# A change to a kernel

A Trainium2 kernel in Tile. Each change is traced through the code before it is run; then its result is given, and at the end why.

## The inputs

From the reference program:

~~~python
D_MODEL = 1024
BATCH = 1
SEQ = 1024
DEPTH = 1
DEC_BATCH = 1
DEC_SEQ = 32
PAST_LEN = 128
CHUNK = 64
SSM_WIDTH = 256
SSM_GROUP = 16
SSM_GROUPS = SSM_WIDTH // SSM_GROUP
SSM_STATE = 64
SGU_WIDTH = 256
SGU_CHUNK = 128
SGU_GROUPS = 4
SGU_GROUP_DIM = SGU_WIDTH // SGU_GROUPS
SB_HEADS = 8
SB_HEAD_DIM = 64
SB_WIDTH = SB_HEADS * SB_HEAD_DIM
SB_BLOCK = 128
N_BRANCH = 3
FFN_HIDDEN = ((8 * D_MODEL + 3 * 256 - 1) // (3 * 256)) * 256
IN_WIDTH = SSM_WIDTH + 2 * SGU_WIDTH + 3 * SB_WIDTH + N_BRANCH * D_MODEL
IN_SPLITS = (SSM_WIDTH,
             SSM_WIDTH + SGU_WIDTH,
             SSM_WIDTH + 2 * SGU_WIDTH,
             SSM_WIDTH + 2 * SGU_WIDTH + SB_WIDTH,
             SSM_WIDTH + 2 * SGU_WIDTH + 2 * SB_WIDTH,
             SSM_WIDTH + 2 * SGU_WIDTH + 3 * SB_WIDTH)
EPS = 1e-6
kernel_name = "hybrid_stream_s5_gmlp_stickbreak_step"
~~~

The reference program's inputs, by name, type and shape:

~~~text
x_prompt: float32 [1, 1024, 1024]
x_sample: float32 [1, 32, 1024]
state_ssm_re: float32 [1, 1, 16, 64]
state_ssm_im: float32 [1, 1, 16, 64]
cache_sb_k: float32 [1, 1, 8, 128, 64]
cache_sb_v: float32 [1, 1, 8, 128, 64]
norm_mix: float32 [1, 1024]
w_in: float32 [1, 1024, 5376]
ssm_a_re: float32 [1, 16, 64]
ssm_a_im: float32 [1, 16, 64]
ssm_b_re: float32 [1, 16, 64, 16]
ssm_b_im: float32 [1, 16, 64, 16]
ssm_c_re: float32 [1, 16, 16, 64]
ssm_c_im: float32 [1, 16, 16, 64]
ssm_d: float32 [1, 256]
ssm_log_dt: float32 [1, 16]
ssm_w_glu: float32 [1, 256, 512]
sgu_norm: float32 [1, 256]
sgu_w: float32 [1, 4, 128, 128]
sgu_b: float32 [1, 4, 128]
w_branch_a: float32 [1, 256, 1024]
w_branch_b: float32 [1, 256, 1024]
w_branch_c: float32 [1, 512, 1024]
w_out: float32 [1, 1024, 1024]
norm_ffn: float32 [1, 1024]
w_gate_up: float32 [1, 1024, 5632]
w_down: float32 [1, 2816, 1024]
norm_final: float32 [1024]
~~~

## The kernel

This version passes the check below. Parts that the changes do not touch are left out, as marked.

~~~python
import math
from contextlib import ExitStack
import concourse.bass as bass
import concourse.tile as tile
from concourse import mybir
from concourse._compat import with_exitstack
from concourse.masks import make_identity
F32 = mybir.dt.float32
F32R = mybir.dt.float32r
BF16 = mybir.dt.bfloat16
I32 = mybir.dt.int32
AF = mybir.ActivationFunctionType
OP = mybir.AluOpType
TP, TS = 1024, 32
T = TP + TS
DM = 1024
KT = DM // 128
NA = 512
NB = T - NA
HALF = (NA, NB)
CHUNKS = ((0, 0, 512, 0), (1, 0, 272, 512), (1, 272, 272, 784))
BLOCKS = tuple((128 * b, 128, b // 4, 128 * (b % 4)) for b in range(8)) + ((1024, 32, 1, 512),)
NH = 8
FF = 2816
EPS = 1e-6
NP = 134
PI2 = 2.0 * math.pi
def dram_bcast(ap, n, off=0):
    return bass.AP(tensor=ap.tensor, offset=ap.offset + off, ap=[[0, 128], [1, n]])
def cmul(eng, t1, t2, dr, di, ar, ai, br, bi):
    eng.tensor_mul(t1, ar, br)
    eng.tensor_mul(t2, ai, bi)
    eng.tensor_sub(dr, t1, t2)
    eng.tensor_mul(t1, ar, bi)
    eng.tensor_mul(t2, ai, br)
    eng.tensor_add(di, t1, t2)
@with_exitstack
def trunk_kernel(ctx: ExitStack, tc: tile.TileContext,
# ... lines 39 to 45 left out
    v, g, s, pe, sp = nc.vector, nc.gpsimd, nc.scalar, nc.tensor, nc.sync
    PSUM, DRAM = bass.MemoryType.PSUM, bass.MemoryType.DRAM
    def pool(name, bufs=1, space=None):
        if space is DRAM:
            return tc.tile_pool(name=name, bufs=bufs, space=space)
        if space is not None:
            return tc.tile_pool(name=name, bufs=bufs, space=space, reuse_waits="tile")
        return tc.tile_pool(name=name, bufs=bufs, reuse_waits="tile")
    consts = ctx.enter_context(pool("consts"))
    dram = ctx.enter_context(pool("dram", 1, DRAM))
    ring = ctx.enter_context(pool("ring", 4))
    hx = ctx.enter_context(pool("hx", 4))
    xp, xs = x_prompt[0], x_sample[0]
    win = w_in[0].rearrange("(k p) c -> p k c", p=128)
    def x_rows(b):
        return xp[128 * b:128 * b + 128] if b < 8 else xs
    q_d = [dram.tile([2, 2, 64, T], F32, name=f"q_d{i}") for i in range(4)]
    k_d = [dram.tile([2, 2, 64, T], F32, name=f"k_d{i}") for i in range(4)]
    v_d = [dram.tile([TP, 256], F32, name=f"v_d{i}") for i in range(4)]
    vs_d = dram.tile([32, 512], F32, name="vs_d")
    us_d = dram.tile([256, 8, NP], F32, name="us_d")
    ys_d = dram.tile([256, 8, NP], F32, name="ys_d")
    AHEAD = (7, 0)
    LATER, SOONER = 4000, 1000
    sig_d = [[[dram.tile([128, HALF[h]], F32, name=f"sig_d{h}_{m}_{br}") for br in range(3)] for m in range(AHEAD[h])]
             for h in range(2)]
    y_d = [[dram.tile([2, 128, HALF[h]], F32, name=f"y_d{k}_{h}") for h in range(2)] for k in range(8)]
    ident = consts.tile([128, 128], F32, name="ident")
    make_identity(nc, ident)
    identb = consts.tile([128, 128], BF16, name="identb")
    v.tensor_copy(identb, ident)
    maskb = consts.tile([128, 128], BF16, name="maskb")
    v.memset(maskb, 0.0)
    g.affine_select(maskb, maskb, pattern=[[-1, 128]], base=0, channel_multiplier=1,
                    compare_op=OP.is_gt, fill=-1e30)
    def split_weights(src, hi=None, lo=None):
        wh = hi if hi is not None else ring.tile([128, 1024], F32R, name="wh")
        wl = lo if lo is not None else ring.tile([128, 1024], F32R, name="wl")
        raw = ring.tile([128, 1024], F32, name="raw", bufs=2)
        o = 0
        for a in src if isinstance(src, list) else [src]:
            if len(a.shape) == 3:
                n = a.shape[1] * a.shape[2]
                sp.dma_start(raw[:, o:o + n].rearrange("p (a b) -> p a b", b=a.shape[2]), a)
                o += n
            else:
                sp.dma_start(raw, a)
        s.activation(wh, raw, AF.Copy)
        g.tensor_sub(wl, raw, wh.bitcast(F32))
        return wh, wl
    def fm_unit(src, c0):
        return [a.rearrange("p (k c) -> p k c", c=128) for a in split_weights(src[:, :, c0:c0 + 128])]
    def tm_units(src, c0):
        us = [split_weights(src[:, 4 * i:4 * i + 4, c0:c0 + 256]) for i in range(2)]
        return [[a.rearrange("p (k c) -> p k c", c=256) for a in u] for u in us]
    def tm_sample(ps, xt2, us):
        for k in range(KT):
            for e in range(2):
                pe.matmul(ps, xt2[:, k, :], us[k // 4][e][:, k % 4], start=(k == 0 and e == 0), stop=(k == KT - 1 and e == 1))
    def add_pair(dst, ps, tmp):
        s.activation(tmp, ps[32:64], AF.Copy)
        v.tensor_add(dst, ps[0:32], tmp)
    def tm_dense(ps, xt, off, rows, us):
        for k in range(KT):
            mm3(ps, xt[0][:, k, off:off + rows], xt[1][:, k, off:off + rows],
                us[k // 4][0][:, k % 4], us[k // 4][1][:, k % 4], k == 0, k == KT - 1)
    def mm3(ps, ah, al, bh, bl, start, stop):
        pe.matmul(ps, ah, bh, start=start, stop=False)
        pe.matmul(ps, ah, bl, start=False, stop=False)
        pe.matmul(ps, al, bh, start=False, stop=stop)
    def fm_dense(ps, unit, xt, o, n, k0=0, nk=KT):
        for k in range(nk):
            mm3(ps, unit[0][:, k0 + k], unit[1][:, k0 + k], xt[0][:, k0 + k, o:o + n], xt[1][:, k0 + k, o:o + n],
                k == 0, k == nk - 1)
    def fm_steps(ps, unit, xt, o, n):
        for k in range(KT):
            mm3(ps, unit[0][:, k], unit[1][:, k], xt[0][:, k, o:o + n], xt[1][:, k, o:o + n], k == 0, k == KT - 1)
            yield 3 * n / 2400.0
    def rstd_of(wk, ss, rows, more=EPS):
        m = wk.tile([128, 4], F32, name="rs_m", bufs=2)
# ... lines 126 to 136 left out
    def rms_rstd(wk, src, rows):
        ss = wk.tile([128, 1], F32, name="rs_ss", bufs=2)
        junk = wk.tile([128, 1024], F32, name="junk", bufs=1)
        s.activation(junk[0:rows], src, AF.Square, scale=1.0 / 32, accum_out=ss[0:rows])
        return rstd_of(wk, ss[0:rows], rows)
    def norm_T(wk, psp, tag, src, dst, gb, rows, hl, off, pair=None):
        r = rms_rstd(wk, src, rows)
        v.scalar_tensor_tensor(dst, src, r, gb[0:rows], op0=OP.mult, op1=OP.mult)
        for q in range(2):
            pt = psp.tile([128, 512], F32, name="ptn", tag=tag, bufs=2)
            for e in range(4):
                k = 4 * q + e
                pe.transpose(pt[:, 128 * e:128 * e + rows], dst[:, 128 * k:128 * k + 128], ident[0:rows, 0:rows])
            pv = pt.rearrange("p (a b) -> p a b", b=128)[:, :, 0:rows]
            hi = hl[0][:, 4 * q:4 * q + 4, off:off + rows]
            s.activation(hi, pv, AF.Copy)
            lo = hl[1][:, 4 * q:4 * q + 4, off:off + rows]
            v.tensor_sub(lo, pv, hi.bitcast(F32))
            if pair is not None:
                g.tensor_copy(pair[:, 4 * q:4 * q + 4, 0:32], hi.bitcast(F32))
                g.tensor_copy(pair[:, 4 * q:4 * q + 4, 32:64], lo.bitcast(F32))
    def half_tile(p, name, tag, dt=F32R):
        return p.tile([128, 8, NB], dt, name=name, tag=tag)
    xn = [(half_tile(hx, f"xnh{h}", "hx"), half_tile(hx, f"xnl{h}", "hx")) for h in range(2)]
    with ExitStack() as ph1:
        ps1 = ph1.enter_context(pool("ps1", 2, PSUM))
        qk = ph1.enter_context(pool("qk", 1))
        kk = ph1.enter_context(pool("kk", 1))
        sam = ph1.enter_context(pool("sam", 1))
        def ps_tile(tag):
            return ps1.tile([128, 512], F32, name="p_" + tag, tag=tag)
        QS = sam.tile([128, 4, 128], F32, name="QS")
        KS = sam.tile([128, 4, 160], F32, name="KS")
        xn2 = sam.tile([128, 8, 64], F32R, name="xn2")
        g.memset(QS, 0.0)
        v_units = []
        with pool("p0", 1) as p0:
            gmix = p0.tile([128, 1024], F32, name="gmix")
            for b in (0, 1, 2, 3, 4, 5, 8, 6, 7):
                t0, rows, h, off = BLOCKS[b]
                xt = p0.tile([128, 1024], F32, name="xt", bufs=3)
                sp.dma_start(xt[0:rows], x_rows(b))
                if b == 0:
                    sp.dma_start(gmix, dram_bcast(norm_mix, 1024))
                if b < 2:
                    v_units.append(tm_units(win, 1792 + 256 * b))
                xg = p0.tile([128, 1024], F32, name="xg", bufs=2)
                norm_T(p0, ps1, "t", xt[0:rows], xg[0:rows], gmix, rows, xn[h], off, xn2 if b == 8 else None)
        def v_dense(wk):
            us = v_units
            for b, hc in [(b, hc) for b in range(6) for hc in range(2)] + [(b, hc) for hc in range(2) for b in (8, 6, 7)]:
                t0, rows, h, off = BLOCKS[b]
                if b == 8:
                    ps = ps_tile("d")[0:64, 0:256]
                    tm_sample(ps, xn2, us[hc])
                    vs = wk.tile([32, 256], F32, name="v32", bufs=2)
                    add_pair(vs, ps, vs)
                    sp.dma_start(sb_v_s[0, 0, 4 * hc:4 * hc + 4].rearrange("h t d -> t h d"),
                                 vs.rearrange("t (h d) -> t h d", d=64))
                    sp.dma_start(vs_d[:, 256 * hc:256 * hc + 256], vs)
                    continue
                ps = ps_tile("d")[0:rows, 0:256]
                tm_dense(ps, xn[h], off, rows, us[hc])
                tc.cur_priority -= SOONER
                v32 = wk.tile([128, 256], F32, name="v32", bufs=2)
                s.activation(v32, ps, AF.Copy)
                sp.dma_start(sb_v_p[0, 0, 4 * hc:4 * hc + 4, t0:t0 + 128].rearrange("h t d -> t h d"),
                             v32.rearrange("t (h d) -> t h d", d=64))
                vc = wk.tile([128, 4, 128], F32R, name="vc", bufs=2)
                v4 = v32.rearrange("p (h d) -> p h d", d=64)
                for e in range(2):
                    o = 64 * e
                    hi = vc[:, e::2, o:o + 64]
                    s.activation(hi, v4[:, e::2, :], AF.Copy)
                    v.tensor_sub(vc[:, e::2, 64 - o:128 - o], v4[:, e::2, :], hi.bitcast(F32))
                for i in range(2):
                    sp.dma_start(v_d[2 * hc + i][t0:t0 + 128, :],
                                 vc[:, 2 * i:2 * i + 2].rearrange("p a b -> p (a b)").bitcast(F32))
                tc.cur_priority += SOONER
        def qk_dense(wk, hp):
            k32 = kk.tile([128, T], F32, name="k32", bufs=1)
            def k_out(q):
                pt = ps_tile("av")
                if q == 4:
                    pe.transpose(pt[0:32, 0:128], k32[:, TP:T], ident)
                    kts = kk.tile([32, 128], F32, name="kts", tag="kt", bufs=3)
                    s.activation(kts, pt[0:32, 0:128], AF.Copy)
                    sp.dma_start(sb_k_s[0, 0, 2 * hp:2 * hp + 2].rearrange("h t d -> t h d"),
                                 kts.rearrange("t (h d) -> t h d", d=64))
                    return
                for e in range(2):
                    b = 2 * q + e
                    pe.transpose(pt[:, 128 * e:128 * e + 128], k32[:, 128 * b:128 * b + 128], ident)
                kt = kk.tile([128, 2, 128], F32, name="kt", bufs=3)
                s.activation(kt, pt[:, 0:256].rearrange("p (a b) -> p a b", b=128), AF.Copy)
                for h2 in range(2):
                    sp.dma_start(sb_k_p[0, 0, 2 * hp + h2, 256 * q:256 * q + 256].rearrange("(b t) d -> t b d", t=128),
                                 kt[:, :, 64 * h2:64 * h2 + 64])
            rest = []
            for which in (1, 0):
                unit = fm_unit(win, 768 + 512 * which + 128 * hp)
                dst = (q_d, k_d)[which][hp]
                for h, o, n, t0 in CHUNKS:
                    ps = ps_tile("d")[:, 0:n]
                    for i, c in enumerate(fm_steps(ps, unit, xn[h], o, n)):
                        yield c
                        if i in (3, 7) and rest and not which:
                            k_out(rest.pop(0))
                            yield 0.22
                    tc.cur_priority -= SOONER
                    qe = wk.tile([128, 2, 512], F32R, name="qe", bufs=2)
                    s.activation(qe[:, 0, 0:n], ps, AF.Copy)
                    full = k32[:, t0:t0 + n] if which else ps
                    if which:
                        s.activation(full, ps, AF.Copy)
                    v.tensor_sub(qe[:, 1, 0:n], full, qe[:, 0, 0:n].bitcast(F32))
                    for h2 in range(2):
                        sp.dma_start(dst[h2].rearrange("l d t -> d l t")[:, :, t0:t0 + n],
                                     qe[64 * h2:64 * h2 + 64, :, 0:n].bitcast(F32))
                    tc.cur_priority += SOONER
                    if not which and t0 + n == T:
                        for h2 in range(2):
                            r = slice(64 * h2, 64 * h2 + 64)
                            c = 32 * hp
                            v.tensor_copy(QS[r, hp, c:c + 32], full[r, n - 32:n])
                if which:
                    v.tensor_copy(KS[:, hp, 128:160], k32[:, TP:T])
                    rest = list(range(5))
        def sgu_consts(wk):
            WT = wk.tile([128, 4, 128], F32, name="WT")
            BB = wk.tile([128, 2, 128], F32, name="BB")
            gs = wk.tile([128, 256], F32, name="gs")
            sp.dma_start(gs, dram_bcast(sgu_norm, 256))
            sp.dma_start(WT, sgu_w[0].rearrange("g t s -> t g s"))
            for h2 in range(2):
                sp.dma_start(BB[64 * h2:64 * h2 + 64],
                             bass.AP(tensor=sgu_b.tensor, offset=sgu_b.offset + 128 * h2, ap=[[0, 64], [256, 2], [1, 128]]))
            return WT, BB, gs
        def sgu(wk, WT, BB, gs):
# ... lines 276 to 281 left out
            VN = wk.tile([128, 9, 256], F32, name="VN")
            us = tm_units(win, 512)
            for b, (t0, rows, h, off) in enumerate(BLOCKS):
                st = wk.tile([128, 2], F32, name="st", bufs=2)
                sm, ss = st[0:rows, 0:1], st[0:rows, 1:2]
                vb = wk.tile([128, 256], F32, name="vb", bufs=2)
                if b == 8:
                    ps = ps_tile("d")[0:64, 0:256]
                    tm_sample(ps, xn2, us)
                    add_pair(vb[0:32], ps, wk.tile([32, 256], F32, name="jk", bufs=1))
# ... lines 292 to 298 left out
                jk = wk.tile([128, 256], F32, name="jk", bufs=1)
# ... lines 300 to 304 left out
            for ft in range(2):
                UB = wk.tile([128, T], F32, name="UB", bufs=1)
# ... lines 307 to 311 left out
                for q in range(3):
# ... lines 313 to 323 left out
                    yt = wk.tile([128, 512], F32, name="yt", bufs=2)
# ... lines 325 to 330 left out
                    yo = wk.tile([128, 2, 512], F32R, name="yo", bufs=2)
# ... lines 332 to 336 left out
        def s5_setup(pl, keep):
            rows = pl.tile([128, 128], F32, name="rows")
# ... lines 339 to 341 left out
            lt = pl.tile([40, 2], F32, name="lt")
# ... lines 343 to 346 left out
            sm = pl.tile([128, 46, 8], F32, name="sm")
            s0 = keep.tile([128, 2, 8], F32, name="s0")
# ... lines 349 to 352 left out
            def new():
                cnt[0] += 1
                return sm[:, cnt[0] - 1, :]
            dt, t, mag, ang, k, r, x2, sn, cs = [new() for _ in range(9)]
            ex = [new() for _ in range(3)]
            def exp(dst, src):
                kf, rr, ki = ex
                v.tensor_scalar(rr, src, 88.0, -87.0, op0=OP.min, op1=OP.max)
# ... lines 361 to 402 left out
            def renorm(xr, xi):
                v.tensor_mul(t1, xr, xr)
                v.tensor_mul(t2, xi, xi)
                v.tensor_add(t1, t1, t2)
                v.tensor_scalar(t1, t1, -0.5, 1.5, op0=OP.mult, op1=OP.add)
                v.tensor_mul(xr, xr, t1)
                v.tensor_mul(xi, xi, t1)
            renorm(cs, sn)
            Pr = pl.tile([128, 8, 9], F32, name="Pr")
            Pi = pl.tile([128, 8, 9], F32, name="Pi")
# ... lines 413 to 416 left out
            te = pl.tile([128, 2, 8, 64], F32, name="te")
            def double(xr, xi, w):
                br, bi = [a[:, :, w:w + 1].to_broadcast([128, 8, w]) for a in (xr, xi)]
                cmul(v, te[:, 0, :, 0:w], te[:, 1, :, 0:w], xr[:, :, w + 1:2 * w + 1], xi[:, :, w + 1:2 * w + 1],
                     xr[:, :, 1:w + 1], xi[:, :, 1:w + 1], br, bi)
# ... lines 422 to 427 left out
            R8 = keep.tile([128, 8, NP], F32, name="R8")
# ... lines 429 to 431 left out
            Er = keep.tile([128, 8, NP], F32, name="Er")
            Ei = keep.tile([128, 8, NP], F32, name="Ei")
# ... lines 434 to 465 left out
            braw = pl.tile([128, 2, 8, 16], F32, name="braw")
            for n, b in enumerate((ssm_b_re, ssm_b_im)):
                sp.dma_start(braw[:, n], bass.AP(tensor=b.tensor, offset=b.offset, ap=[[16, 128], [2048, 8], [1, 16]]))
            Br = pl.tile([128, 8, 16], F32, name="Br")
            Bi = pl.tile([128, 8, 16], F32, name="Bi")
            tb = pl.tile([128, 2, 8, 16], F32, name="tb")
            fb = [a[:, :, None].to_broadcast([128, 8, 16]) for a in (fr, fi)]
            cmul(v, tb[:, 0], tb[:, 1], Br, Bi, braw[:, 0], braw[:, 1], fb[0], fb[1])
            big = pl.tile([128, 2, 8, 8, 16], F32, name="big")
            tg = pl.tile([128, 2, 4, 9, 16], F32, name="tg")
# ... lines 476 to 480 left out
            BT = keep.tile([128, 2, 8, 128], F32, name="BT")
# ... lines 482 to 487 left out
            craw = pl.tile([128, 2, 128], F32, name="craw")
# ... lines 489 to 495 left out
            CT = pl.tile([128, 2, 8, 16], F32, name="CT")
            v.tensor_copy(CT, pt[:, 0:256].rearrange("p (n a b) -> p n a b", n=2, b=16))
            CAr = keep.tile([128, 8, 9, 16], F32, name="CAr")
            CAi = keep.tile([128, 8, 9, 16], F32, name="CAi")
# ... lines 500 to 504 left out
            Bd = pl.tile([128, 2, 8, 32], F32, name="Bd", tag="te")
# ... lines 506 to 510 left out
            KK = pl.tile([32, 8, 128], F32, name="KK", tag="big")
# ... lines 512 to 520 left out
            dc = pl.tile([32, 8], F32, name="dc")
            dr = pl.tile([8, 32], F32, name="dr")
# ... lines 523 to 526 left out
            eye = pl.tile([32, 16], F32, name="eye")
            v.tensor_add(eye, ident[0:32, 0:16], ident[0:32, 16:32])
            td = pl.tile([32, 8, 16], F32, name="td")
            v.tensor_mul(td, eye[:, None, :].to_broadcast([32, 8, 16]), dc[:, :, None].to_broadcast([32, 8, 16]))
            v.tensor_add(KK[:, :, 0:16], KK[:, :, 0:16], td)
            D = keep.tile([128, 16, 128], F32, name="D")
# ... lines 533 to 537 left out
        def ua_dense(wk):
            for ft in range(2):
                unit = fm_unit(win, 128 * ft)
                ua = wk.tile([128, 8, NP], F32, name="ua", tag="s5b", bufs=4)
# ... lines 542 to 552 left out
        def s5_main(pl, S):
            U = pl.tile([128, 16, NP], F32, name="U", tag="s5b", bufs=4)
# ... lines 555 to 557 left out
            V = pl.tile([128, 2, 8, NP], F32, name="V", tag="s5b", bufs=4)
# ... lines 559 to 565 left out
            W = pl.tile([128, 2, 8, NP], F32, name="W", tag="s5b", bufs=4)
            X = V
            Q = pl.tile([128, 2, 8, NP], F32, name="Q", tag="s5b", bufs=4)
# ... lines 569 to 584 left out
            Z = W
            cmul(v, Q[:, 0], Q[:, 1], Z[:, 0], Z[:, 1], Er, Ei, X[:, 0], X[:, 1])
            fin = pl.tile([128, 4, 8], F32, name="fin")
# ... lines 588 to 592 left out
            fo = pl.tile([32, 128], F32, name="fo", tag="sgl", bufs=1)
# ... lines 594 to 597 left out
            Y = Q.rearrange("p a b n -> p (a b) n")
            G = X.rearrange("p a b n -> p (a b) n")
# ... lines 600 to 613 left out
            gw = pl.tile([128, 2, 1024], F32R, name="gw", tag="s5b", bufs=4)
# ... lines 615 to 625 left out
            yh = pl.tile([128, 2, 8 * NP], F32R, name="yh", tag="s5b", bufs=4)
            yl = pl.tile([128, 2, 8 * NP], F32R, name="yl", tag="s5b", bufs=4)
# ... lines 628 to 631 left out
            za = pl.tile([128, 2, T], F32, name="za", tag="s5b", bufs=4)
            for c in range(4):
                for m in range(2):
                    pz = []
                    for e in range(2):
                        ps = ps_tile("av")[:, 0:n]
                        mt = 128 * (m + 2 * e)
                        fill(1.3)
                        for k in range(2):
                            mm3(ps, wh[:, k, mt:mt + 128], wl[:, k, mt:mt + 128],
                                yh[:, k, n * c:n * c + n], yl[:, k, n * c:n * c + n], k == 0, k == 1)
                        pz.append(ps)
                    sg = pl.tile([128, 2 * NP], F32, name="sgl", bufs=1)
                    s.activation(sg, pz[1], AF.Sigmoid)
                    p3 = pz[0].rearrange("p (j n) -> p j n", n=NP)
                    s3 = sg.rearrange("p (j n) -> p j n", n=NP)
                    for lo, cnt, base in ((0, 128, 0), (129, 4, TP)):
                        dst = za[:, m, base:base + 8 * cnt].rearrange("p (n j) -> p j n", j=8)[:, 2 * c:2 * c + 2, :]
                        v.tensor_mul(dst, p3[:, :, lo:lo + cnt], s3[:, :, lo:lo + cnt])
            for m in range(2):
                yo = pl.tile([128, 2, T], F32R, name="yoa", tag="s5b", bufs=4)
                s.activation(yo[:, 0], za[:, m], AF.Copy)
                v.tensor_sub(yo[:, 1], za[:, m], yo[:, 0].bitcast(F32))
                for h in range(2):
                    sp.dma_start(y_d[m][h].rearrange("l p t -> p l t"), yo[:, :, NA * h:NA * h + HALF[h]].bitcast(F32))
        def attention(at, qk_tasks):
            cnt = [0]
            def load_head(hp, h2):
                kt = at.tile([128, TP], F32R, name="kst", bufs=2)
                sp.dma_start(kt.bitcast(F32), k_d[hp][h2].rearrange("l d t -> (l d) t")[:, 0:TP])
                vt = at.tile([128, 8, 128], F32R, name="vt", bufs=2)
                sp.dma_start(vt.bitcast(F32), v_d[hp].rearrange("(sb s) c -> s sb c", s=128)[:, :, 128 * h2:128 * h2 + 128])
                return kt, vt
            heads = {}
            ck = sample_past(at)
            diags = [[at.tile([128, 512], F32R, name=f"wd{i}{e}") for e in range(2)] for i in range(2)]
            for d in diags:
                for a in d:
                    g.tensor_scalar(a[:, 0:128], ident, 0.0, None, op0=OP.mult)
            def stage_a(hp, tp, h2):
                if (hp, h2) not in heads:
                    heads[hp, h2] = load_head(hp, h2)
                kst = heads[hp, h2][0]
                q2 = at.tile([128, 2, 256], F32R, name="q2", bufs=3)
                for e in range(2):
                    sp.dma_start(q2[64 * e:64 * e + 64].bitcast(F32),
                                 q_d[hp][h2].rearrange("l d t -> d l t")[:, :, 256 * tp:256 * tp + 256])
                ws = []
                for tt in range(2):
                    i = 2 * tp + tt
                    n = 128 * (i + 1)
                    cs = ((0, max(n, 256)),) if n <= 512 else (((0, 384), (384, 256)) if n == 640 else
                                                             ((0, 384), (384, 384)) if n == 768 else
                                                             ((0, 512), (512, n - 512)))
                    sg = at.tile([128, 1024], F32, name="sg", bufs=4)
                    om = at.tile([128, 1025], F32, name="om", bufs=3)
                    g.memset(om[:, n:n + 1], 1.0)
                    for c0, w in cs:
                        z = ps_tile("z")
                        last = c0 + w >= n
                        pe.matmul(z[:, 0:w], q2[:, 0, 128 * tt:128 * tt + 128], kst[:, c0:c0 + w], start=True, stop=False)
                        pe.matmul(z[:, 0:w], q2[:, 1, 128 * tt:128 * tt + 128], kst[:, c0:c0 + w], start=False, stop=not last)
                        if last:
                            d0 = n - 128 - c0
                            pe.matmul(z[:, d0:d0 + 128], identb, maskb, start=False, stop=True)
                        e = min(w, n - c0)
                        s.activation(om[:, c0:c0 + e], z[:, 0:e], AF.Sigmoid, scale=-0.125)
                        s.activation(sg[:, c0:c0 + e], z[:, 0:e], AF.Sigmoid, scale=0.125)
                    rev = om[:, 0:n][:, ::-1]
                    v.tensor_tensor_scan(rev, rev, rev, 1.0, op0=OP.mult, op1=OP.bypass)
                    v.tensor_mul(sg[:, 0:n], sg[:, 0:n], om[:, 1:n + 1])
                    ws.append(sg)
                    yield ws, 2 * n / 2400.0 + 0.06
            def stage_b(hp, tp, h2, ws):
                vt = heads[hp, h2][1]
                av = ps_tile("av")[:, 0:256]
                hl = {}
                def turn(p):
                    pt = ps_tile("t")
                    diag = p == tp
                    for e in range(4):
                        if diag and e == 0:
                            continue
                        sb, tt = 2 * p + 1 - e // 2, e % 2
                        pe.transpose(pt[:, 128 * e:128 * e + 128], ws[tt][:, 128 * sb:128 * sb + 128], ident)
                    lo = 128 if diag else 0
                    if diag:
                        wh, wl = diags[cnt[0] % 2]
                        cnt[0] += 1
                    else:
                        wh = at.tile([128, 512], F32R, name="wth", bufs=2)
                        wl = at.tile([128, 512], F32R, name="wtl", bufs=2)
                    s.activation(wh[:, lo:512], pt[:, lo:512], AF.Copy)
                    v.tensor_sub(wl[:, lo:512], pt[:, lo:512], wh[:, lo:512].bitcast(F32))
                    hl[p] = wh, wl
                def apply(p):
                    wh, wl = hl.pop(p)
                    for i in range(2):
                        lhs = vt[:, 2 * p + 1 - i, :]
                        pe.matmul(av, lhs, wh[:, 256 * i:256 * i + 256], start=(p == 0 and i == 0), stop=False)
                        pe.matmul(av, lhs, wl[:, 256 * i:256 * i + 256], start=False, stop=(p == tp and i == 1))
                for p in range(tp + 1):
                    turn(p)
                    yield 0.44
                    if p:
                        apply(p - 1)
                        yield 0.44
                apply(tp)
                a, b = slice(64 * h2, 64 * h2 + 64), slice(64 - 64 * h2, 128 - 64 * h2)
                yo = at.tile([128, 2, 256], F32R, name="yo", bufs=1)
                ty = yo[:, 1].bitcast(F32)
                s.activation(ty[a], av[b], AF.Copy)
                v.tensor_add(ty[a], av[a], ty[a])
                s.activation(yo[a, 0], ty[a], AF.Copy)
                v.tensor_sub(yo[a, 1], ty[a], yo[a, 0].bitcast(F32))
                o = 256 * (tp % 2)
                sp.dma_start(y_d[4 + hp][tp // 2].rearrange("l p t -> p l t")[a, :, o:o + 256], yo[a].bitcast(F32))
                yield 0.44
            units = [(hp, 3 - tp if 2 * hp + h2 == 7 else tp, h2) for hp in range(4) for h2 in range(2) for tp in range(4)]
            ratio = 0.7
            def run_a(u):
                for ws, c in stage_a(*u):
                    fill(ratio * c)
                return ws
            ws = run_a(units[0])
            for i, u in enumerate(units):
                nxt, done = None, True
                if i + 1 < len(units):
                    if (units[i + 1][0], 0) not in heads:
                        finish(qk_tasks[units[i + 1][0]])
                    nxt = stage_a(*units[i + 1])
                    done = False
                for c in stage_b(*u, ws):
                    fill(ratio * c)
                    if not done:
                        try:
                            wn, c = next(nxt)
                            fill(ratio * c)
                        except StopIteration:
                            done = True
                if not done:
                    for wn, c in nxt:
                        fill(ratio * c)
                if nxt is not None:
                    ws = wn
                if i == 30:
                    sample_attention(at, ck)
        def sample_past(wk):
            ck = wk.tile([128, 8, 64], F32, name="ck")
            sp.dma_start(ck, cache_sb_k[0, 0].rearrange("h s d -> s h d"))
            return ck
        def sample_attention(wk, ck):
            pt = ps_tile("t")
            for hp in range(4):
                pe.transpose(pt[:, 128 * hp:128 * hp + 128], ck[:, 2 * hp:2 * hp + 2].rearrange("p a b -> p (a b)"), ident)
            s.activation(KS[:, :, 0:128], pt.rearrange("p (a b) -> p a b", b=128), AF.Copy)
            cv = wk.tile([128, 1024], F32, name="cv", tag="kst", bufs=2)
            CV = cv[:, 0:512].rearrange("p (h d) -> p h d", d=64)
            VS = cv[0:32, 512:1024]
            sp.dma_start(CV, cache_sb_v[0, 0].rearrange("h s d -> s h d"))
            sp.dma_start(VS, vs_d)
            po = ps_tile("av")
            for gr in range(2):
                z = ps_tile("z")
                for e in range(4):
                    hp, r = e, slice(64 * gr, 64 * gr + 64)
                    pe.matmul(z[:, 0:160], QS[r, hp, :], KS[r, hp, :], start=(e == 0), stop=(e == 3))
                sg = wk.tile([128, 1024], F32, name="sgs", tag="sg", bufs=4)[:, 0:160]
                om = wk.tile([128, 1025], F32, name="oms", tag="om", bufs=3)[:, 0:161]
                s.activation(sg, z[:, 0:160], AF.Sigmoid, scale=0.125)
                s.activation(om[:, 0:160], z[:, 0:160], AF.Sigmoid, scale=-0.125)
                v.memset(om[:, 160:161], 1.0)
                for e in range(4):
                    for a, fill in ((sg, 0.0), (om, 1.0)):
                        d = a[32 * e:32 * e + 32, 128:160]
                        g.affine_select(d, d, pattern=[[-1, 32]], base=0, channel_multiplier=1,
                                        compare_op=OP.is_gt, fill=fill)
                rev = om[:, 0:160][:, ::-1]
                v.tensor_tensor_scan(rev, rev, rev, 1.0, op0=OP.mult, op1=OP.bypass)
                v.tensor_mul(sg, sg, om[:, 1:161])
                pt = ps_tile("t")
                pe.transpose(pt[:, 0:128], sg[:, 0:128], ident)
                pe.transpose(pt[0:32, 128:256], sg[:, 128:160], ident)
                wt = wk.tile([128, 512], F32, name="wts", tag="wtl", bufs=2)
                v.tensor_copy(wt[:, 0:128], pt[:, 0:128])
                v.tensor_copy(wt[0:32, 128:256], pt[0:32, 128:256])
                for e in range(4):
                    h = 2 * e + gr
                    o = po[64 * gr:64 * gr + 64, 32 * e:32 * e + 32]
                    pe.matmul(o, CV[:, h, :], wt[:, 32 * e:32 * e + 32], start=True, stop=False)
                    pe.matmul(o, VS[:, 64 * h:64 * h + 64], wt[0:32, 128 + 32 * e:160 + 32 * e], start=False, stop=True)
            yo = wk.tile([128, 2, 256], F32R, name="yos", tag="yo", bufs=1)[:, :, 0:128]
            v.tensor_copy(yo[:, 0], po[:, 0:128])
            v.tensor_sub(yo[:, 1], po[:, 0:128], yo[:, 0].bitcast(F32))
            for hp in range(4):
                sp.dma_start(y_d[4 + hp][1].rearrange("l p t -> p l t")[:, :, 512:544],
                             yo[:, :, 32 * hp:32 * hp + 32].bitcast(F32))
        def gate_ahead(wk, half, m):
            for br in range(3):
                unit = fm_unit(win, 2304 + 1024 * br + 128 * m)
                for h, o, n, t0 in CHUNKS:
                    if h != half:
                        continue
                    ps = ps_tile("d")[:, 0:n]
                    yield from fm_steps(ps, unit, xn[h], o, n)
                    sg = wk.tile([128, 512], F32, name="sga", tag="qe", bufs=2)[:, 0:n]
                    s.activation(sg, ps, AF.Sigmoid)
                    sp.dma_start(sig_d[half][m][br][:, o:o + n], sg)
        tasks = []
        credit = [0.0]
        low = [0]
        def fill(us):
            credit[0] += us
            tc.cur_priority += low[0]
            fill_(us)
            tc.cur_priority -= low[0]
        def fill_(us):
            while tasks and credit[0] > 0:
                try:
                    credit[0] -= next(tasks[0])
                except StopIteration:
                    tasks.pop(0)
        def finish(task):
            while task in tasks:
                fill(1.0)
# ... lines 857 to 859 left out
        with pool("s5k", 1) as s5k:
            sgc = sgu_consts(s5k)
            with pool("s5t", 1) as s5t, pool("pv", 1) as pv:
                S = s5_setup(s5t, s5k)
# ... lines 864 to 866 left out
            low[0] = LATER
            with pool("sgu", 1) as sg:
                sgu(sg, *sgc)
            with pool("s5m", 1) as s5m:
                ua_dense(s5m)
                s5_main(s5m, S)
        with pool("at", 1) as at:
            attention(at, qk_tasks)
        while tasks:
            fill(1.0)
    late = ctx.enter_context(pool("late", 1))
    hy = ctx.enter_context(pool("hy", 4))
    ps2 = ctx.enter_context(pool("ps2", 6, PSUM))
    hS = late.tile([32, 1024], F32, name="hS")
    mt2 = late.tile([128, 8, 64], F32R, name="mt2")
    gb = late.tile([128, 1024], F32, name="gb", tag="g", bufs=1)
    def ps_any():
        return ps2.tile([128, 512], F32, name="p2", tag="p2")
    H = [None, None]
    def h_rows(b):
        return H[b // 4][:, b % 4, :] if b < 8 else hS
    def load_h(half, after):
        H[half] = hx.tile([128, 4, 1024], F32, name=f"h{half}", tag="hx")
        v.tensor_copy(H[half][:, 0, 0:1], after[:, 0:1])
        sp.dma_start(H[half], xp[NA * half:NA * half + NA].rearrange("(b t) c -> t b c", t=128))
        if half:
            sp.dma_start(hS, xs)
    def gates(half, wk):
# ... lines 895 to 902 left out
        def gate(m):
            sig = []
            for br in range(3):
                sg = wk.tile([128, NB], F32, name="sgg", bufs=6)
# ... lines 907 to 919 left out
        for i, m in enumerate(order):
# ... lines 921 to 923 left out
            acc = wk.tile([128, NB], F32, name="acc", bufs=2)
# ... lines 925 to 943 left out
    def out_proj(half, mt):
        wo = w_out[0].rearrange("(k p) c -> p k c", p=128)
        for q in range(4):
            us = tm_units(wo, 256 * q)
            for b, (t0, rows, h, off) in enumerate(BLOCKS):
# ... lines 949 to 951 left out
                if b == 8:
                    ps = ps_any()[0:64, 0:256]
                    tm_sample(ps, mt2, us)
                    tmp = late.tile([32, 512], F32, name="htmp")[:, 0:256]
# ... lines 956 to 961 left out
    def norm2(half, wk, xt):
        for b, (t0, rows, h, off) in enumerate(BLOCKS):
            if h != half:
                continue
            xb = wk.tile([128, 1024], F32, name="xb")
            norm_T(wk, ps2, "t2", h_rows(b), xb[0:rows], gb, rows, xt, off)
# ... lines 968 to 972 left out
    with pool("wf", 2) as wk:
# ... lines 974 to 978 left out
        gfin = late.tile([128, 1024], F32, name="gfin", tag="g", bufs=1)
        sp.dma_start(gfin, bass.AP(tensor=norm_final.tensor, offset=norm_final.offset, ap=[[0, 128], [1, 1024]]))
        x2 = (xA, xB)
        wgu = w_gate_up[0].rearrange("(k p) c -> p k c", p=128)
        NG = FF // 256
        def up_group(gr):
            act = hy.tile([128, 2, 2 * T], F32R, name="act", tag="hy")
# ... lines 986 to 990 left out
            for e, (h, o, n, t0) in order:
# ... lines 992 to 994 left out
                sl = wk.tile([128, 512], F32, name="sl", bufs=2)
# ... lines 996 to 1005 left out
        def final_norm(b, ss):
# ... lines 1007 to 1009 left out
            yo = wk.tile([128, 1024], F32, name="xb")
# ... lines 1011 to 1021 left out
        def down_groups(parts, last):
# ... lines 1023 to 1029 left out
            for b in (0, 1, 2, 8, 3, 4, 5, 6, 7) if last else (8, 0, 1, 2, 3, 4, 5, 6, 7):
                t0, rows, h, off = BLOCKS[b]
                hr = h_rows(b)
                if last:
                    ss = wk.tile([128, 2], F32, name="ss2")
                for n in range(2):
                    cs = slice(512 * n, 512 * n + 512)
                    if b == 8:
# ... lines 1038 to 1042 left out
                        tmp = late.tile([32, 512], F32, name="htmp")
# ... lines 1044 to 1051 left out
                    if last:
                        junk = wk.tile([128, 1024], F32, name="junk", bufs=1)
# ... lines 1054 to 1068 left out
_INS = ["x_prompt", "x_sample", "state_ssm_re", "state_ssm_im", "cache_sb_k", "cache_sb_v",
# ... lines 1070 to 1072 left out
_OUTS = [(1, 1024, 1024), (1, 32, 1024), (1, 1, 16, 64), (1, 1, 16, 64), (1, 1, 8, 1024, 64), (1, 1, 8, 1024, 64),
         (1, 1, 16, 64), (1, 1, 16, 64), (1, 1, 8, 32, 64), (1, 1, 8, 32, 64), (1, 1, 32, 256)]
def kernel(**inputs):
# ... lines 1076 to 1081 left out
    for name in _INS:
        a = _np.ascontiguousarray(inputs[name])
        arrays[f"in_{name}_dram"] = a
        args.append(nc.dram_tensor(f"in_{name}_dram", a.shape, mybir.dt.from_np(a.dtype), kind="ExternalInput").ap())
    for i, shape in enumerate(_OUTS):
        args.append(nc.dram_tensor(f"out_{i}_dram", shape, F32, kind="ExternalOutput").ap())
# ... lines 1088 to 1092 left out
~~~

## The check

Each version is built for the chip and then run in the instruction-level simulator with its race detector on. The run must end, and the outputs must be finite and agree with the reference within bounds. A version can fail by a data race, a semaphore race, a deadlock, NaN or inf, wrong values, a read of memory that it has not written, or a refusal by the build. The simulator fills memory that was never written with NaN and refuses most reads of bytes that still belong to an earlier tile. Tile gives a tile its slot at its first write; tiles of one tag take their slots in the order in which the code first writes them, while other ready work may be reordered; a deadlock over slots is found when the kernel is built.

## Change 1, to the kernel above

~~~diff
--- before.py
+++ after.py
@@ -53,7 +53,7 @@
         return tc.tile_pool(name=name, bufs=bufs, reuse_waits="tile")
     consts = ctx.enter_context(pool("consts"))
     dram = ctx.enter_context(pool("dram", 1, DRAM))
-    ring = ctx.enter_context(pool("ring", 4))
+    rings = []
     hx = ctx.enter_context(pool("hx", 4))
     xp, xs = x_prompt[0], x_sample[0]
     win = w_in[0].rearrange("(k p) c -> p k c", p=128)
@@ -61,11 +61,11 @@
         return xp[128 * b:128 * b + 128] if b < 8 else xs
     q_d = [dram.tile([2, 2, 64, T], F32, name=f"q_d{i}") for i in range(4)]
     k_d = [dram.tile([2, 2, 64, T], F32, name=f"k_d{i}") for i in range(4)]
-    v_d = [dram.tile([TP, 256], F32, name=f"v_d{i}") for i in range(4)]
+    v_d = [dram.tile([TP + 1, 128], F32, name=f"v_d{i}") for i in range(4)]
     vs_d = dram.tile([32, 512], F32, name="vs_d")
     us_d = dram.tile([256, 8, NP], F32, name="us_d")
     ys_d = dram.tile([256, 8, NP], F32, name="ys_d")
-    AHEAD = (7, 0)
+    AHEAD = (7, 4)
     LATER, SOONER = 4000, 1000
     sig_d = [[[dram.tile([128, HALF[h]], F32, name=f"sig_d{h}_{m}_{br}") for br in range(3)] for m in range(AHEAD[h])]
              for h in range(2)]
@@ -79,9 +79,9 @@
     g.affine_select(maskb, maskb, pattern=[[-1, 128]], base=0, channel_multiplier=1,
                     compare_op=OP.is_gt, fill=-1e30)
     def split_weights(src, hi=None, lo=None):
-        wh = hi if hi is not None else ring.tile([128, 1024], F32R, name="wh")
-        wl = lo if lo is not None else ring.tile([128, 1024], F32R, name="wl")
-        raw = ring.tile([128, 1024], F32, name="raw", bufs=2)
+        wh = hi if hi is not None else rings[-1].tile([128, 1024], F32R, name="wh")
+        wl = lo if lo is not None else rings[-1].tile([128, 1024], F32R, name="wl")
+        raw = rings[-1].tile([128, 1024], F32, name="raw", bufs=2)
         o = 0
         for a in src if isinstance(src, list) else [src]:
             if len(a.shape) == 3:
@@ -160,6 +160,7 @@
     xn = [(half_tile(hx, f"xnh{h}", "hx"), half_tile(hx, f"xnl{h}", "hx")) for h in range(2)]
     with ExitStack() as ph1:
         ps1 = ph1.enter_context(pool("ps1", 2, PSUM))
+        rings.append(ph1.enter_context(pool("ring1", 3)))
         qk = ph1.enter_context(pool("qk", 1))
         kk = ph1.enter_context(pool("kk", 1))
         sam = ph1.enter_context(pool("sam", 1))
@@ -184,6 +185,10 @@
                 norm_T(p0, ps1, "t", xt[0:rows], xg[0:rows], gmix, rows, xn[h], off, xn2 if b == 8 else None)
         def v_dense(wk):
             us = v_units
+            z = wk.tile([1, 128], F32, name="vz")
+            v.memset(z, 0.0)
+            for i in range(4):
+                sp.dma_start(v_d[i][0:1, :], z)
             for b, hc in [(b, hc) for b in range(6) for hc in range(2)] + [(b, hc) for hc in range(2) for b in (8, 6, 7)]:
                 t0, rows, h, off = BLOCKS[b]
                 if b == 8:
@@ -202,16 +207,8 @@
                 s.activation(v32, ps, AF.Copy)
                 sp.dma_start(sb_v_p[0, 0, 4 * hc:4 * hc + 4, t0:t0 + 128].rearrange("h t d -> t h d"),
                              v32.rearrange("t (h d) -> t h d", d=64))
-                vc = wk.tile([128, 4, 128], F32R, name="vc", bufs=2)
-                v4 = v32.rearrange("p (h d) -> p h d", d=64)
-                for e in range(2):
-                    o = 64 * e
-                    hi = vc[:, e::2, o:o + 64]
-                    s.activation(hi, v4[:, e::2, :], AF.Copy)
-                    v.tensor_sub(vc[:, e::2, 64 - o:128 - o], v4[:, e::2, :], hi.bitcast(F32))
                 for i in range(2):
-                    sp.dma_start(v_d[2 * hc + i][t0:t0 + 128, :],
-                                 vc[:, 2 * i:2 * i + 2].rearrange("p a b -> p (a b)").bitcast(F32))
+                    sp.dma_start(v_d[2 * hc + i][1 + t0:129 + t0, :], v32[:, 128 * i:128 * i + 128])
                 tc.cur_priority += SOONER
         def qk_dense(wk, hp):
             k32 = kk.tile([128, T], F32, name="k32", bufs=1)
@@ -656,18 +653,32 @@
                     sp.dma_start(y_d[m][h].rearrange("l p t -> p l t"), yo[:, :, NA * h:NA * h + HALF[h]].bitcast(F32))
         def attention(at, qk_tasks):
             cnt = [0]
+            zrow = at.tile([1, 4, 64], F32, name="zrow")
+            v.memset(zrow, 0.0)
             def load_head(hp, h2):
-                kt = at.tile([128, TP], F32R, name="kst", bufs=2)
+                kt = at.tile([128, TP], F32R, name="kst", bufs=3)
                 sp.dma_start(kt.bitcast(F32), k_d[hp][h2].rearrange("l d t -> (l d) t")[:, 0:TP])
-                vt = at.tile([128, 8, 128], F32R, name="vt", bufs=2)
-                sp.dma_start(vt.bitcast(F32), v_d[hp].rearrange("(sb s) c -> s sb c", s=128)[:, :, 128 * h2:128 * h2 + 128])
+                va = at.tile([128, 12, 64], F32, name="va", bufs=1)
+                vb = at.tile([128, 12, 64], F32, name="vb", bufs=1)
+                for tl, r0 in ((va, 0), (vb, 1)):
+                    src = v_d[hp][r0:r0 + TP, 64 * h2:64 * h2 + 64].rearrange("(b s) c -> s b c", s=128)
+                    sp.dma_start(tl[:, 0:8], src)
+                    if r0:
+                        sp.dma_start(tl[0:127, 8:12], src[0:127, 1::2])
+                        sp.dma_start(tl[127:128, 8:12], zrow)
+                    else:
+                        sp.dma_start(tl[:, 8:12], src[:, 1::2])
+                vt = at.tile([128, 12, 2, 64], F32R, name="vt", bufs=3)
+                v.tensor_sub(va, va, vb)
+                s.activation(vt[:, :, 0, :], va, AF.Copy)
+                v.tensor_sub(vt[:, :, 1, :], va, vt[:, :, 0, :].bitcast(F32))
                 return kt, vt
             heads = {}
             ck = sample_past(at)
             diags = [[at.tile([128, 512], F32R, name=f"wd{i}{e}") for e in range(2)] for i in range(2)]
             for d in diags:
-                for a in d:
-                    g.tensor_scalar(a[:, 0:128], ident, 0.0, None, op0=OP.mult)
+                for e, a in enumerate(d):
+                    g.tensor_scalar(a[:, 0:128], ident, 0.0, 1.0 - e, op0=OP.mult, op1=OP.add)
             def stage_a(hp, tp, h2):
                 if (hp, h2) not in heads:
                     heads[hp, h2] = load_head(hp, h2)
@@ -683,9 +694,7 @@
                     cs = ((0, max(n, 256)),) if n <= 512 else (((0, 384), (384, 256)) if n == 640 else
                                                              ((0, 384), (384, 384)) if n == 768 else
                                                              ((0, 512), (512, n - 512)))
-                    sg = at.tile([128, 1024], F32, name="sg", bufs=4)
-                    om = at.tile([128, 1025], F32, name="om", bufs=3)
-                    g.memset(om[:, n:n + 1], 1.0)
+                    om = at.tile([128, 1024], F32, name="om", bufs=4)
                     for c0, w in cs:
                         z = ps_tile("z")
                         last = c0 + w >= n
@@ -696,15 +705,17 @@
                             pe.matmul(z[:, d0:d0 + 128], identb, maskb, start=False, stop=True)
                         e = min(w, n - c0)
                         s.activation(om[:, c0:c0 + e], z[:, 0:e], AF.Sigmoid, scale=-0.125)
-                        s.activation(sg[:, c0:c0 + e], z[:, 0:e], AF.Sigmoid, scale=0.125)
                     rev = om[:, 0:n][:, ::-1]
                     v.tensor_tensor_scan(rev, rev, rev, 1.0, op0=OP.mult, op1=OP.bypass)
-                    v.tensor_mul(sg[:, 0:n], sg[:, 0:n], om[:, 1:n + 1])
-                    ws.append(sg)
+                    ws.append(om)
                     yield ws, 2 * n / 2400.0 + 0.06
+            avs = {}
             def stage_b(hp, tp, h2, ws):
                 vt = heads[hp, h2][1]
-                av = ps_tile("av")[:, 0:256]
+                if h2 == 0:
+                    avs[hp, tp] = ps_tile("av")
+                av2 = avs[hp, tp]
+                av = av2[:, 256 * h2:256 * h2 + 256]
                 hl = {}
                 def turn(p):
                     pt = ps_tile("t")
@@ -727,7 +738,8 @@
                 def apply(p):
                     wh, wl = hl.pop(p)
                     for i in range(2):
-                        lhs = vt[:, 2 * p + 1 - i, :]
+                        b = 8 + p if p == tp and i == 0 else 2 * p + 1 - i
+                        lhs = vt[:, b].rearrange("p l d -> p (l d)")
                         pe.matmul(av, lhs, wh[:, 256 * i:256 * i + 256], start=(p == 0 and i == 0), stop=False)
                         pe.matmul(av, lhs, wl[:, 256 * i:256 * i + 256], start=False, stop=(p == tp and i == 1))
                 for p in range(tp + 1):
@@ -737,18 +749,20 @@
                         apply(p - 1)
                         yield 0.44
                 apply(tp)
-                a, b = slice(64 * h2, 64 * h2 + 64), slice(64 - 64 * h2, 128 - 64 * h2)
-                yo = at.tile([128, 2, 256], F32R, name="yo", bufs=1)
-                ty = yo[:, 1].bitcast(F32)
-                s.activation(ty[a], av[b], AF.Copy)
-                v.tensor_add(ty[a], av[a], ty[a])
-                s.activation(yo[a, 0], ty[a], AF.Copy)
-                v.tensor_sub(yo[a, 1], ty[a], yo[a, 0].bitcast(F32))
-                o = 256 * (tp % 2)
-                sp.dma_start(y_d[4 + hp][tp // 2].rearrange("l p t -> p l t")[a, :, o:o + 256], yo[a].bitcast(F32))
+                if h2:
+                    ty = at.tile([64, 512], F32, name="ty")
+                    yo = at.tile([64, 2, 512], F32R, name="yo")
+                    s.activation(ty, av2[64:128], AF.Copy)
+                    v.tensor_add(ty, av2[0:64], ty)
+                    s.activation(yo[:, 0], ty, AF.Copy)
+                    v.tensor_sub(yo[:, 1], ty, yo[:, 0].bitcast(F32))
+                    o = 256 * (tp % 2)
+                    for e in range(2):
+                        sp.dma_start(y_d[4 + hp][tp // 2].rearrange("l p t -> p l t")[64 * e:64 * e + 64, :, o:o + 256],
+                                     yo[:, :, 256 * e:256 * e + 256].bitcast(F32))
                 yield 0.44
-            units = [(hp, 3 - tp if 2 * hp + h2 == 7 else tp, h2) for hp in range(4) for h2 in range(2) for tp in range(4)]
-            ratio = 0.7
+            units = [(hp, 3 - tp if hp == 3 else tp, h2) for hp in range(4) for tp in range(4) for h2 in range(2)]
+            ratio = 1.0
             def run_a(u):
                 for ws, c in stage_a(*u):
                     fill(ratio * c)
@@ -785,7 +799,7 @@
             for hp in range(4):
                 pe.transpose(pt[:, 128 * hp:128 * hp + 128], ck[:, 2 * hp:2 * hp + 2].rearrange("p a b -> p (a b)"), ident)
             s.activation(KS[:, :, 0:128], pt.rearrange("p (a b) -> p a b", b=128), AF.Copy)
-            cv = wk.tile([128, 1024], F32, name="cv", tag="kst", bufs=2)
+            cv = wk.tile([128, 1024], F32, name="cv", tag="kst", bufs=3)
             CV = cv[:, 0:512].rearrange("p (h d) -> p h d", d=64)
             VS = cv[0:32, 512:1024]
             sp.dma_start(CV, cache_sb_v[0, 0].rearrange("h s d -> s h d"))
@@ -796,8 +810,8 @@
                 for e in range(4):
                     hp, r = e, slice(64 * gr, 64 * gr + 64)
                     pe.matmul(z[:, 0:160], QS[r, hp, :], KS[r, hp, :], start=(e == 0), stop=(e == 3))
-                sg = wk.tile([128, 1024], F32, name="sgs", tag="sg", bufs=4)[:, 0:160]
-                om = wk.tile([128, 1025], F32, name="oms", tag="om", bufs=3)[:, 0:161]
+                sg = wk.tile([128, 160], F32, name="sgs", bufs=2)
+                om = wk.tile([128, 1024], F32, name="oms", tag="om", bufs=4)[:, 0:161]
                 s.activation(sg, z[:, 0:160], AF.Sigmoid, scale=0.125)
                 s.activation(om[:, 0:160], z[:, 0:160], AF.Sigmoid, scale=-0.125)
                 v.memset(om[:, 160:161], 1.0)
@@ -820,7 +834,7 @@
                     o = po[64 * gr:64 * gr + 64, 32 * e:32 * e + 32]
                     pe.matmul(o, CV[:, h, :], wt[:, 32 * e:32 * e + 32], start=True, stop=False)
                     pe.matmul(o, VS[:, 64 * h:64 * h + 64], wt[0:32, 128 + 32 * e:160 + 32 * e], start=False, stop=True)
-            yo = wk.tile([128, 2, 256], F32R, name="yos", tag="yo", bufs=1)[:, :, 0:128]
+            yo = wk.tile([128, 2, 512], F32R, name="yos", tag="yo")[:, :, 0:128]
             v.tensor_copy(yo[:, 0], po[:, 0:128])
             v.tensor_sub(yo[:, 1], po[:, 0:128], yo[:, 0].bitcast(F32))
             for hp in range(4):
@@ -874,6 +888,7 @@
             attention(at, qk_tasks)
         while tasks:
             fill(1.0)
+    rings.append(ctx.enter_context(pool("ring", 4)))
     late = ctx.enter_context(pool("late", 1))
     hy = ctx.enter_context(pool("hy", 4))
     ps2 = ctx.enter_context(pool("ps2", 6, PSUM))
~~~

### Trace

1. The diff in order.
 - Pool `ring` becomes a list `rings`: `ring1` with 3 buffers opened inside `ph1`, and `ring` with 4 opened after it. `split_weights` takes tags `wh`, `wl`, `raw` from `rings[-1]`.
 - `v_d[i]` becomes [1025, 128] F32. `AHEAD` becomes (7, 4).
 - `v_dense` zeroes row 0 of `v_d` from a new tile `vz`, drops `vc`, and stores raw `v32` at row offset 1.
 - `load_head`: `kst` has 3 buffers, with new `va`, `vb` (1 buffer each) and `vt` [128, 12, 2, 64] (3 buffers), plus `zrow`.
 - `diags` are filled with 1 (hi) and 0 (lo).
 - `stage_a` drops `sg` and its multiply. `om` is [128, 1024] with 4 buffers.
 - `stage_b` shares one `av` bank between the two heads, in columns 0:256 and 256:512, and has new `ty` and `yo`.
 - Units are reordered so `h2` is innermost, and `ratio` is 1.0.
 - `sample_attention` follows the tag sizes `kst`, `om`, `yo`, and `sgs` gets its own tag.

2. Algebra of the new attention. The scan leaves P_j, the product of `om` from j to n-1. The old weight is P_{j+1} - P_j. Summation by parts gives the sum of P_j (v_{j-1} - v_j), plus v_{n-1}. `va` loads rows from r0 = 0, so its row j holds v_{j-1} and row 0 is the zero row. `vb` loads from r0 = 1, so it holds v_j. The difference `v.tensor_sub(va, va, vb)` has the right sign.

3. Is the end term v_{n-1} present? Blocks 8 to 11 copy blocks 1, 3, 5, 7, and `tl[127:128, 8:12]` receives `zrow` in `vb`, so the last row holds v_{n-2} rather than v_{n-2} - v_{n-1}. That adds P_{n-1} v_{n-1}. `maskb` keeps only p > j, so j = n-1 is masked for every row, `om` there is sigmoid(large) = 1, and P_{n-1} = 1. For tp = 0, `apply(0)` uses b = 8 for i = 0 and b = 0 for i = 1. For tp = 3 and p = 3 it uses 11 and 6; for p = 1 it uses 3 and 2. The values hold.

4. The skipped quarter of the diagonal turn (e = 0, the upper block for tt = 0) is entirely future. P is 1 there, and `1.0 - e` writes 1 to hi and 0 to lo. The sum over that block telescopes and matches step 3.

5. Are bytes of `om` past n read? `turn` reads `ws[tt][:, 128 * sb:...]`. With tt = 0 and p = tp the highest sb is 2tp, ending at 128(2tp+1) = n. With tt = 1 it ends at 128(2tp+2) = n. The removed `g.memset(om[:, n:n + 1], 1.0)` has no reader left.

6. Shared `av` bank: head 0's group stops in `apply(tp)` before head 1's first `start=True` in the code. The Trainium skill's PSUM page says that flag clears the bank's written bits and keeps the data, so finished columns 0:256 survive. The read is `av2[64:128]` by ACT, then `av2[0:64]` plus SBUF `ty` by DVE: one PSUM input. The output rows 64e with columns 256e match head e. The bank stays held over `k_out`, which also uses tag `av` with 2 slots; the other slot can serve it. At i = 30 `po` takes that other slot.

7. Head buffers: `kst` and `vt` have three slots each, and in the code (1,0) is first loaded after the last uses of (0,0), so at most two heads are live at once. (1,1) is written after the last uses of (0,0) in the code. `cv` is fourth-generation in tag `kst`, and in the code neither (3,0) nor (3,1) has a reader of its `kst` tile left when `cv` is first written. `om`: two tiles of unit i and two of unit i+1, four slots. `va` at one buffer makes head loads serial, waiting only on earlier DVE and ACT work.

8. `AHEAD` = (7, 4): `sig_d[1]` gets four m entries of [128, 544], and `gate_ahead` writes columns `o:o + n` of 0:272 and 272:544. The task list, `gate` and `gates` are left out; nothing is assumed about them.

9. Ring depth. Which tiles of tag `wh` are live together in phase 1? In the `p0` loop, `if b < 2: v_units.append(tm_units(win, 1792 + 256 * b))`. `tm_units` calls `split_weights` for i in range(2), with neither `hi` nor `lo`. So b = 0 makes W0, W1 and b = 1 makes W2, W3: four `wh` and four `wl` tiles. Apart from the `g.tensor_sub` in `split_weights`, which reads `wh`, their only readers in the printed code are the matmuls of `v_dense`, through `us[hc]`. `pool("ring1", 3)` gives each of those tags three slots; `raw` overrides its count with `bufs=2`, while `wh` and `wl` do not.

10. First writes come in code order: W0, W1, W2 take the slots. W3's `s.activation(wh, raw, AF.Copy)` needs a release of W0, W1 or W2. When does W0 get released? `v_dense` visits (0,0), (0,1), (1,0), (1,1), ..., (5,1), then (8,0), (6,0), (7,0), then (8,1), (6,1), (7,1). W0 and W1 are read up to (7,0), and W2 up to (7,1).

11. Can (7,0) run before W3 exists? At (0,0), `tm_dense` uses W0 for k = 0..3 and W1 for k = 4..7, and finishes. At (0,1), k = 0..3 use W2, and k = 4 needs `us[1]` = W3, so the tile of tag `d` for (0,1) stays unfinished. (1,0) can take the other `d` slot and finish. (1,1) then takes that slot, writes k = 0..3 and stops at W3. Tag `d` has two slots (`ps1` has 2), both now held by groups that need W3. (2,0) cannot get a slot. Even without that fill, tag `d` is first written in code order, so the tiles (1,1) to (5,1) must each get a slot before (7,0), and each needs W3 to free its slot.

12. The cycle: W3 waits for (7,0) to free a slot; (7,0) waits for a `d` slot behind (0,1) and (1,1); these wait for W3. Might an intermediate release break it? `v_units` is read over whole heads and nothing else frees those tiles; a slot comes back only after all accessors. Where `v_dense` is called lies in left-out lines, but wherever that is, the order inside it is printed. Before the change the ring had four buffers, exactly the four units, so this wait did not exist.

13. Remaining: `v_d` row 0 is written by `vz` and rows 1 to 1024 by `v_d[2 * hc + i][1 + t0:129 + t0, :]`, so the `r0 = 1` reads reach row 1024, inside 1025. All new DMAs keep partitions in dim 0. The later `ring` has four buffers; its use sits mostly in left-out functions.

14. Weighing: the attention rewrite holds in value and in slots. The three-deep `ring1` against four simultaneously live weight pairs is certain on every schedule and is met when slots are assigned at build. The forecast is a deadlock over slots.

Verdict before the run: it deadlocks (chance of passing: 4 in 100).

### Result

The version deadlocked.

~~~text
DeadlockException: Deadlock detected!
Tile wh_218 (needed by I-222, InstActivation from kernel.py::93) is waiting for a slot of tag 'wh' (without tag= or offset=, a tile's tag is its name) of pool 'ring1' (bufs=3); all of that tag's slots are held by wh_169, wh_175, wh_212.
Tile p_d_955 (needed by I-956, InstMatmult from kernel.py::113) is waiting for a slot of tag 'd' of pool 'ps1' (bufs=2); all of that tag's slots are held by p_d_895, p_d_925.
Tile raw_1492 (needed by I-1493, InstDMACopy from kernel.py::89) is waiting for a slot of tag 'raw' (without tag= or offset=, a tile's tag is its name) of pool 'ring1' (bufs=2); all of that tag's slots are held by raw_1392, raw_220.
If the tiles on a line above must be live at the same time, raise bufs= for their tag or give some of them another tag.
  line 1103, in kernel: with _tile.TileContext(nc) as tc:
~~~

## Trying a fix

Steps 9 to 12 found it: wh_218 is W3, behind wh_169, wh_175 and wh_212 in the three slots of `ring1`; p_d_955 waits behind p_d_895 and p_d_925. The raw line follows. Finishing half `hc` 0 first frees W0 and W1 without W3, so three slots suffice.

~~~diff
--- before.py
+++ after.py
@@ -190,5 +190,5 @@
             for i in range(4):
                 sp.dma_start(v_d[i][0:1, :], z)
-            for b, hc in [(b, hc) for b in range(6) for hc in range(2)] + [(b, hc) for hc in range(2) for b in (8, 6, 7)]:
+            for b, hc in [(b, hc) for hc in range(2) for b in (0, 1, 2, 3, 4, 5, 8, 6, 7)]:
                 t0, rows, h, off = BLOCKS[b]
                 if b == 8:
~~~

All nine units of `hc` 0 read only W0 and W1, so their `d` tiles drain, and W3 then takes a freed slot before `hc` 1. A fourth buffer would add 8 KiB per partition beside the larger attention tiles, whose printed sizes already bring the total near 207 KiB. The risk left is a hidden fault: space in that phase, or left-out gate code under the new `AHEAD`. The printed slot counts otherwise hold. Chance of passing: 83 in 100.

The patched version passed the check.

The run confirms that hc-outer order closes the slot cycle and that this version fits; it was not run on a chip. It did not test the forecast's near 207 KiB total or a fourth buffer. The patch cures the fault and keeps the whole change. It gives up the alternation of both `hc` on one block, and W3's conversion must now wait for the last `hc` 0 block. The printed code shows no second place to mend.

## Why change 1 failed

Tiles of one tag need as many slots as must be live at once, by the settled slot order, and the order of the readers sets that number. Block-outer order puts readers of W3 ahead of the last readers of W0 and W1, so all four weight pairs must be live. Before the change, four buffers in `pool("ring", 4)` covered that order.

On a chip. The build stops while the instructions are being ordered, so no program exists and nothing reaches a chip.

The trace in hindsight. The forecast was right, and its cause is the real one; steps 9 and 10 decided it. Step 11 is false in "(1,0) can take the other `d` slot and finish" and "(1,1) then takes that slot": the held `d` tiles are 30 ids apart, one iteration, and so is the waiting one, so likely (0,1) and (1,0) hold both slots. Its "both now held by groups that need W3" is false for the same reason: an `hc` 0 group reads only W0 and W1, and (1,0) is likely held up by its `v32` tile, whose first write comes after that of (0,1). The cycle of step 12 stands without them, and the patched version, which changes only the order of the blocks, bears it out. Where `v_dense` is called is left out. In step 7, "`cv` is fourth-generation in tag `kst`" is false: eight head loads come before it, so `cv` is the ninth tile over three slots, the third generation.

To carry over. When a pool's `bufs` is lowered, count the tiles of each tag that a list holds for later readers, such as the four `wh` tiles in `v_units`, and trace whether the reader that frees one can run before the next is written.
